# A change to a kernel

A Trainium2 kernel in raw Bass. Each change is traced through the code before it is run; then its result is given, and at the end why.

## The inputs

From the reference program:

~~~python
D_MODEL = 1024
BATCH = 1
SEQ = 512
DEPTH = 1
CHUNK = 64
EPS = 1e-6
NEG_INF = -1e30
ATT_HEADS = 8
ATT_HEAD_DIM = 64
ATT_WIDTH = ATT_HEADS * ATT_HEAD_DIM
LEFT_CHUNKS = 8
BAND_CHUNKS = LEFT_CHUNKS + 1
BAND = BAND_CHUNKS * CHUNK
REL_MAX = 128
REL_BUCKETS = (CHUNK - 1) + REL_MAX + 1
SSM_WIDTH = D_MODEL - ATT_WIDTH
SSM_GROUP = 16
SSM_GROUPS = SSM_WIDTH // SSM_GROUP
SSM_STATE = 64
MIX_WIDTH = ATT_WIDTH + SSM_WIDTH
IN_WIDTH = 3 * ATT_WIDTH + SSM_WIDTH
MEM_LEN = 256
MEM_HEADS = 4
MEM_HEAD_DIM = D_MODEL // MEM_HEADS
PEER_HEADS = 8
PEER_KEYS = 128
PEER_EXPERTS = PEER_KEYS * PEER_KEYS
PEER_TOPK = 16
PEER_QDIM = 256
PEER_BLOCK = 128
DEPTH_2 = 2
SSD_HEAD_DIM = 64
SSD_INNER = D_MODEL
SSD_HEADS = SSD_INNER // SSD_HEAD_DIM
SSD_GROUPS = 2
SSD_STATE = 128
SSD_CONV = 4
SSD_CHUNK = 128
SSD_XBC = SSD_INNER + 2 * SSD_GROUPS * SSD_STATE
MLA_HEADS = D_MODEL // 128
MLA_NOPE = 128
MLA_ROPE = 64
MLA_V = 128
MLA_Q_LORA = D_MODEL // 2
MLA_QBLOCK = 128
def setup_inputs(seed=0):
    out = dict(first_inputs(seed))
    for name, value in second_inputs(seed + 1).items():
        if name != "x":
            out[name + "_2"] = value
    return out
def setup_inputs(seed=0):
    import zlib
    import numpy as np
    out = dict(_drawn_inputs(seed))
    spreads = {}
    factors = {'att_q_g': 2.762,
     'ssm_lam_re': 33.251,
     'ssm_b_glu': 6.856,
     'norm_mem_g': 8.0,
     'norm_memkv_g': 7.022,
     'mem_q_g': 8.0,
     'mem_k_g': 8.0,
     'norm1_g_2': 3.117,
     'ssd_conv_b_2': 8.0,
     'ssd_d_2': 64.0,
     'ssd_norm_g_2': 23.997,
     'mla_q_norm_g_2': 8.0,
     'mla_kv_norm_g_2': 8.0,
     'gdn_norm_g_2': 8.0,
     'norm2_g_2': 2.867,
     'final_norm_g_2': 7.945}
    for name, (base, spread) in spreads.items():
        noise = np.random.default_rng([zlib.crc32(name.encode()), seed]).standard_normal(out[name].shape)
        drawn = base * np.exp(spread * noise) if base else spread * noise
        out[name] = jnp.asarray(drawn.astype(out[name].dtype))
    for name, factor in factors.items():
        out[name] = (out[name] * factor).astype(out[name].dtype)
    return out
~~~

## The kernel

This version passes the check below. Parts that the changes do not touch are left out, as marked.

~~~python
import math
from contextlib import ExitStack, contextmanager
import concourse.bass as bass
from concourse import mybir
F32 = mybir.dt.float32
F32R = mybir.dt.float32r
I32 = mybir.dt.int32
U32 = mybir.dt.uint32
ALU = mybir.AluOpType
ACT = mybir.ActivationFunctionType
AX = mybir.AxisListType
P = 128
T = 512
TT = T // P
# ... lines 15 to 52 left out
class Norm:
    NAMES = "squared_act squared_dve summed rooted inverse spread scaled high low"
    def __init__(self, nc, x, y, chunks, group, tools, width, gain, scratch, banks, pair=None, mean=True, parts=1):
        self.nc, self.x, self.chunks, self.group, self.width, self.gain = nc, x, chunks, group, width, gain
        self.scratch, self.banks, self.pair, self.mean, self.parts = scratch, banks, pair, mean, parts
# ... lines 58 to 67 left out
    def act(self, act, ahead=None):
# ... lines 69 to 76 left out
        if self.pair:
            for c in range(self.chunks):
                act.wait_ge(self.scaled, c + 1)
                nc.scalar.copy(self.pair[0](c), self.y(c)).then_inc(self.high, 1)
# ... lines 81 to 125 left out
class Split:
# ... lines 127 to 131 left out
    def act(self, act):
        for c in range(self.chunks):
            self.nc.scalar.copy(self.pair[0](c), self.x(c)).then_inc(self.high, 1)
# ... lines 135 to 153 left out
class Weights:
    def __init__(self, nc, held, ring):
        def sem(name):
            return held.enter_context(nc.semaphore(name))
# ... lines 158 to 169 left out
    def split_high(self, act, kc):
# ... lines 171 to 174 left out
        self.nc.scalar.copy(self.wH[:, g % 2, 0:kc * P], self.ring[:, g % SLOTS, 0:kc * P]).then_inc(self.high_made, 1)
    def wait_low(self, eng, g):
        eng.wait_ge(self.low_made[g % 2], g // 2 + 1)
    def split_low(self, eng, ops, kc, at=None):
# ... lines 179 to 182 left out
        ops.tensor_tensor(self.wL[:, g % 2, 0:kc * P], self.ring[:, g % SLOTS, 0:kc * P],
                          self.wH[:, g % 2, 0:kc * P].bitcast(F32), ALU.subtract).then_inc(self.low_made[g % 2], 1)
# ... lines 185 to 200 left out
class Fold:
    NAMES = "high low squared added summed rooted inverse"
    def __init__(self, nc, x, chunks, gain, pair, rstd, tools, spare, bank):
        self.nc, self.x, self.chunks, self.gain, self.pair, self.rstd, self.bank = nc, x, chunks, gain, pair, rstd, bank
        _, self.eps, _, _, self.ones = tools
# ... lines 206 to 212 left out
    def dve_split(self, dve):
        for c in range(self.chunks):
            dve.wait_ge(self.high, c + 1)
            self.nc.vector.scalar_tensor_tensor(self.pair[1](c), self.x(c), self.gain(c), self.pair[0](c).bitcast(F32), ALU.mult,
                                                ALU.subtract).then_inc(self.low, 1)
# ... lines 218 to 223 left out
    def dve_add(self, dve):
        for c in range(1, self.chunks):
# ... lines 226 to 228 left out
            self.nc.vector.tensor_tensor(self.rstd, self.rstd, self.squares(c), ALU.add).then_inc(self.added, 1)
    def pe_sum(self, pe):
        pe.wait_ge(self.added, self.chunks - 1)
        self.nc.tensor.matmul(self.bank[:, 0:self.n], self.ones, self.rstd, start=True, stop=True).then_inc(self.summed, 1)
# ... lines 233 to 240 left out
class Normalised:
# ... lines 242 to 246 left out
    def act(self, act, c):
        act.wait_ge(self.scaled, c + 1)
        self.nc.scalar.copy(self.pair[0](c), self.room(c)).then_inc(self.high, 1)
# ... lines 250 to 262 left out
def linears(nc, name, specs, weights, banks, pre=None, fold=None, fold_late=None, beside=None, spill=None, fill=None, ahead=None):
# ... lines 264 to 266 left out
    with stage(nc, " ".join(pre_names + step_names + [f"{name}_moved"])) as (block, *sems):
# ... lines 268 to 280 left out
        def run_steps(eng, which, i, only=None):
# ... lines 282 to 356 left out
        def _(eng):
            if pre:
                pre.pe(eng)
            for i, (sp, f) in enumerate(tiles):
# ... lines 361 to 367 left out
                for c in range(sp.kc):
                    if sp.fed and f == 0:
                        eng.wait_ge(sp.fed.low, c + 1)
                    half, w = (base + i) % 2, slice(c * P, (c + 1) * P)
# ... lines 372 to 437 left out
def linear_tokens(nc, name, w, at, x, kc, ring, banks, rows, out, aside=None):
# ... lines 439 to 458 left out
def rmsnorm(nc, name, x, y, chunks, group, tools, width, gain, scratch, banks, mean=True, parts=1, ahead=None):
    alone(nc, name, Norm(nc, x, y, chunks, group, tools, width, gain, scratch, banks, mean=mean, parts=parts), ahead)
# ... lines 461 to 479 left out
def attention(nc, name, heads, scores, keys, scale, bias, values, depth, place, out, banks, sc, pr, pt, stats, ident,
              aside=None):
    jobs = [(h, q) for h in range(heads) for q in range(TT)]
    with stage(nc, f"{name}_scored {name}_masked {name}_max {name}_exp {name}_inv {name}_probs {name}_turned "
# ... lines 484 to 491 left out
        def _(pe):
# ... lines 493 to 509 left out
            for j in range(len(jobs) + 3):
                if j < len(jobs):
                    h, q = jobs[j]
                    if j >= 3:
                        pe.wait_ge(masked, j - 2)
# ... lines 515 to 523 left out
        def _(dve):
# ... lines 525 to 532 left out
            for j, (h, q) in enumerate(jobs):
# ... lines 534 to 536 left out
                if b is None:
                    nc.vector.tensor_scalar(sc[:, j % 2, 0:w], score_banks[j % 3][:, 0:w], scale, None, ALU.mult).then_inc(masked, 1)
                else:
                    nc.vector.scalar_tensor_tensor(sc[:, j % 2, 0:w], score_banks[j % 3][:, 0:w], scale, b, ALU.mult, ALU.add)\
                        .then_inc(masked, 1)
                dve.wait_ge(masked, j + 1)
# ... lines 543 to 548 left out
        def _(act):
            def copy(j):
                h, q = jobs[j]
                act.wait_ge(turned, j + 1)
                if h >= 2 and q == 0:
                    act.wait_ge(mixed, h - 1)
                w = keys(q) * P
                nc.scalar.copy(pt[:, h % 2, 0:keys(q), q * P:(q + 1) * P],
                               banks[2 + j % 2][:, 0:w].rearrange("p (k n) -> p k n", n=P)).then_inc(copied, 1)
            def store(h):
                act.wait_ge(mixed, h + 1)
                nc.scalar.copy(out(h), banks[4 + h % 2][place(h), :]).then_inc(stored, 1)
# ... lines 561 to 582 left out
def double_angle(nc, link, s, c, tmp, times=3):
# ... lines 584 to 598 left out
def first_block(nc, dram, psum, hT, scratch, ring, weights, rstd, tools, spare, ident, iota):
    banks = [psum[:, b, :] for b in range(8)]
    with ExitStack() as held:
# ... lines 602 to 621 left out
        def mix():
            with ExitStack() as phase:
# ... lines 624 to 640 left out
                with ExitStack() as tables:
                    ssm = StateTables(nc, tables, mixT[:, 4:8, :], scratch)
                    with ExitStack() as att:
                        bias = att.enter_context(nc.sbuf_tensor("bias", [P, HEADS1, 512], F32))
                        ssm.prepare(dram, col, cols, bias)
                        def half(h):
# ... lines 647 to 714 left out
class StateTables:
    def __init__(self, nc, held, room, scratch):
        def sb(name, shape, dt=F32):
            return held.enter_context(nc.sbuf_tensor(name, shape, dt))
# ... lines 719 to 730 left out
    def prepare(self, dram, col, cols, bias):
        nc, power, cre, cim, c1, c2 = self.nc, self.power, self.cre, self.cim, self.c1, self.c2
        step, lre, mag, sn, cs, tmp, turns, fr, fi, den, zr_, th, aim = (self.par[:, i, :] for i in range(13))
        with stage(nc, "c_loaded step_done angles_ready exps_done sines_done dve_step bias_loaded bias_masked") as (
# ... lines 735 to 743 left out
            def _(pool):
                pool.wait_ge(bias_loaded, 16)
                nc.gpsimd.memset(bias[0:64, :, 448:512], NEG).then_inc(masked, 1)
# ... lines 747 to 799 left out
        link = Chain(eng, step)
# ... lines 801 to 815 left out
def state_space(nc, tables, col, uT, banks, scratch, ring):
# ... lines 817 to 820 left out
    with stage(nc, "b_ready turned_in scanned products y_ready y_summed y_activated dve_step pool_step") as (
# ... lines 822 to 843 left out
        def _(dve):
            v = nc.vector
            link = Chain(dve, dve_step)
            for i in range(N):
# ... lines 848 to 860 left out
                v.tensor_tensor_scan(w[:, 3, :], m, w[:, 1, :], 0.0, ALU.mult, ALU.add).then_inc(scanned, 1)
# ... lines 862 to 921 left out
def experts(nc, dram, hT, folded, scaled_to, rstd, weights, scratch, banks, ident, iota):
    with ExitStack() as held:
        def sb(name, shape, dt=F32):
            return held.enter_context(nc.sbuf_tensor(name, shape, dt))
# ... lines 926 to 942 left out
def choose_and_dot(nc, dram, weights, xnH, xnL, iota, room, qT, keys, hT, scratch, banks, ident):
# ... lines 944 to 947 left out
    with ExitStack() as held:
        def sb(name, shape, dt=F32):
            return held.enter_context(nc.sbuf_tensor(name, shape, dt))
# ... lines 951 to 968 left out
        with stage(nc, "spilled scored kept dve_step logits exps gates_ready turned laid hot used tokens_done block_filled "
# ... lines 970 to 1003 left out
            def _(pe):
# ... lines 1005 to 1013 left out
                def dot(n, c0=0, c1=DC):
# ... lines 1015 to 1018 left out
                    for c in range(c0, c1):
                        half, w = (base + n) % 2, slice(c * P, (c + 1) * P)
# ... lines 1021 to 1049 left out
            def _(act):
# ... lines 1051 to 1069 left out
                for t in range(TT):
# ... lines 1071 to 1076 left out
                    for k, dst in enumerate((first, second, gateT)):
                        nc.scalar.copy(dst[:, t * P:(t + 1) * P], banks[6][:, k * P:(k + 1) * P]).then_inc(laid, 1)
# ... lines 1079 to 1093 left out
            def _(dve):
# ... lines 1095 to 1112 left out
                def choose(t):
# ... lines 1114 to 1131 left out
                    v.tensor_tensor(gate, top[:], top[:, :, 0:1].to_broadcast([P, PH, TOP]), ALU.subtract).then_inc(logits, 1)
# ... lines 1133 to 1174 left out
def combine(nc, dram, weights, fetched, hT, banks):
# ... lines 1176 to 1178 left out
    with ExitStack() as held:
        def sb(name, shape, dt=F32):
            return held.enter_context(nc.sbuf_tensor(name, shape, dt))
        aH, aL = sb("act_high", [P, 2, T], F32R), sb("act_low", [P, 2, T], F32R)
        with stage(nc, "weighed act_high_ready act_low_ready summed added refilled") as (
# ... lines 1184 to 1199 left out
            def _(act):
                for n in range(PK):
# ... lines 1202 to 1204 left out
                    nc.scalar.copy(aH[:, n % 2, :], A[:, n % HELD, :]).then_inc(act_high, 1)
# ... lines 1206 to 1208 left out
            def _(pe):
                for n in range(PK):
                    weights.wait_low(pe, base + n)
                    pe.wait_ge(act_low, n + 1)
                    half = (base + n) % 2
                    for d in range(DC):
                        w = slice(d * P, (d + 1) * P)
                        last = product(nc, banks[d], weights.wH[:, half, w], weights.wL[:, half, w], aH[:, n % 2, :], aL[:, n % 2, :],
# ... lines 1217 to 1221 left out
            def _(dve):
# ... lines 1223 to 1228 left out
                for n in range(PK):
# ... lines 1230 to 1232 left out
                    v.tensor_tensor(aL[:, n % 2, :], A[:, n % HELD, :], aH[:, n % 2, :].bitcast(F32), ALU.subtract).then_inc(act_low, 1)
                    if 0 < n and n + 1 < PK:
                        weights.split_low(dve, v, DC)
                dve.wait_ge(refilled, 16)
                for d in range(DC):
                    if d < DC - 1:
                        dve.wait_ge(summed, d + 1)
# ... lines 1240 to 1247 stand in the diff
DT_ROWS, BETA_ROWS, A_ROWS = 0, 32, 64
SSD_HEADS, GDN_HEADS = 16, 8
GDN_SCALE = 128 ** -0.5
def rope_tables(nc, dram, const, cosT, sinT, vecs, scratch, ahead):
# ... lines 1252 to 1254 left out
    with stage(nc, "positions_loaded reduced sines_done dve_step") as (block, loaded, reduced, sines, dve_step):
# ... lines 1256 to 1266 left out
        def _(dve):
# ... lines 1268 to 1270 left out
            link(nc.vector.tensor_scalar(ang, ang, const[:, CONST["inv_freq"][0]:CONST["inv_freq"][0] + 1], None, ALU.mult))
# ... lines 1272 to 1280 left out
def conv_steps(nc, xp, weight, bias, acc, rstd):
    def tile(f, k=0):
        return xp[:, bass.ds(f, 1), k:k + T].squeeze(1)
    def first_tap(f, ps, s):
        if bias is None:
            return nc.vector.tensor_scalar(acc[s], tile(f, 3), weight(f, 3), None, ALU.mult)
        return nc.vector.tensor_scalar(acc[s], tile(f, 3), weight(f, 3), bias(f), ALU.mult, ALU.add)
    def tap(k):
        return lambda f, ps, s: nc.vector.scalar_tensor_tensor(acc[s], tile(f, k), weight(f, k), acc[s], ALU.mult, ALU.add)
# ... lines 1290 to 1292 left out
def second_block(nc, dram, psum, hT, scratch, ring, weights, rstd, tools, spare, ones, ident):
    banks = [psum[:, b, :] for b in range(8)]
    with ExitStack() as held:
        def sb(name, shape, dt=F32):
            return held.enter_context(nc.sbuf_tensor(name, shape, dt))
        const = sb("consts_sb", [P, whole(CONST_N)])[:, 0:CONST_N]
        cosT = sb("cosT", [P, T])
        sinT = sb("sinT", [P, T])
        vecs = sb("vec2", [P, LAYERS, whole(VEC2_N)])[:, :, 0:VEC2_N]
        small = sb("small", [P, T])
# ... lines 1303 to 1308 stand in the diff
        acc = [scratch[:, s, :] for s in range(SLOTS)]
        rope_tables(nc, dram, const, cosT[:], sinT[:], vecs, scratch, Ahead(weights, dram["w_gdn_qkv"], 0))
        def col(name, k=0):
            return vec[:, bass.ds(VEC2[name][0] + k, 1)]
        def cst(name, k=0, n=None):
            a, w = CONST[name]
            return const[:, a + k:a + (k + n if n else w)]
# ... lines 1316 to 1321 left out
        def parts_of(src, high, low):
            return [("act", False, lambda f, ps, s: nc.scalar.copy(part(high, f), part(src, f))),
                    ("dve", False, lambda f, ps, s: nc.vector.tensor_tensor(part(low, f), part(src, f), part(high, f).bitcast(F32),
                                                                            ALU.subtract))]
# ... lines 1326 to 1393 left out
def narrow_rows(nc, small, cum, smallN, cumN, col, ones, banks, ident, scratch):
    x, neg_abs, e, rate = scratch[:, 7, :], scratch[:, 1, :], scratch[:, 2, :], scratch[:, 3, 0:1]
    with stage(nc, "shifted magnitude logs rates beta_ready dve_step rows_ready turned copied") as (
# ... lines 1397 to 1405 left out
        def _(act):
# ... lines 1407 to 1412 left out
            for n, dst in enumerate((smallN, cumN)):
                act.wait_ge(turned, n + 1)
                nc.scalar.copy(dst[:].rearrange("p a b -> p (a b)"), banks[2 + n]).then_inc(copied, 1)
        @block.vector
        def _(dve):
# ... lines 1418 to 1421 left out
            link(v.memset(cum[:], 0.0))
# ... lines 1423 to 1425 left out
            link(v.scalar_tensor_tensor(x, x, 0.0, e, ALU.max, ALU.add))
            v.tensor_copy(small[0:32, :], x[0:32, :])
            v.tensor_copy(small[64:128, :], x[64:128, :])
            link(v.tensor_scalar(e, x, rate, -1.0, ALU.mult, ALU.mult))
# ... lines 1430 to 1438 stand in the diff
    return nc.tensor.matmul(bank, ident[rows, base + h:base + h + 1].to_broadcast([32, P]), src[rows, :], start=True, stop=True)
def wide(ap):
    return ap.unsqueeze(1).to_broadcast([ap.shape[0], TT, P])
def tiles4(bank):
    return bank.rearrange("p (t n) -> p t n", n=P)
def duality(nc, dram, layer, xn, yT, z_steps, small, cum, smallN, cumN, col, cst, ones, ring, weights, rstd, banks, ident, scratch, acc):
    with ExitStack() as held:
        def sb(name, shape, dt=F32):
            return held.enter_context(nc.sbuf_tensor(f"{name}_{layer}", shape, dt))
        xp = sb("ssd_xbc", [P, whole(12 * (T + 3))])[:, 0:12 * (T + 3)].rearrange("p (c n) -> p c n", n=T + 3)
        with stage(nc, "ssd_zeroed") as (block, zeroed):
            @block.vector
            def _(dve):
                nc.vector.memset(xp[:, :, 0:3], 0.0)
        linears(nc, "ssd_in", [Linear("ssd_xbc", dram["w_ssd_xbc"], layer * 12, 12, DC, xn, conv_steps(
            nc, xp, lambda f, k: col("conv_ssd", f * 4 + k), lambda f: col("conv_ssd_b", f), acc, rstd), lag=True),
# ... lines 1455 to 1463 left out
        chunk_ends = tiles4(cum[0:32, :])[:, :, P - 1:P].squeeze(2)
        with stage(nc, "turned scaled b_turned b_copied cb_done cb_copied row_spread last_copied exps dve_step ends_ready") as (
                block, turned, scaled, b_turned, b_copied, cb_done, cb_copied, spread, last_copied, exps, dve_step, ends):
            @block.tensor
            def _(pe):
                for j in range(8):
                    t, half = divmod(j, 2)
# ... lines 1471 to 1483 left out
                for h in range(SSD_HEADS):
                    last = nc.tensor.matmul(banks[6][:, h * TT:(h + 1) * TT], ident[0:32, h:h + 1].to_broadcast([32, P]),
                                            chunk_ends, start=True, stop=True)
                last.then_inc(spread, 1)
            @block.scalar
            def _(act):
                for g in range(2):
                    act.wait_ge(b_turned, g + 1)
                    nc.scalar.copy(Bn[:, g], tiles4(banks[2 + g])).then_inc(b_copied, 1)
                    act.wait_ge(cb_done, g + 1)
                    nc.scalar.copy(CBT[:, g], tiles4(banks[4 + g])).then_inc(cb_copied, 1)
                act.wait_ge(spread, 1)
                nc.scalar.copy(last_cum[:].rearrange("p h t -> p (h t)"), banks[6][:, 0:SSD_HEADS * TT]).then_inc(last_copied, 1)
# ... lines 1497 to 1501 left out
            def _(dve):
                v = nc.vector
                link = Chain(dve, dve_step)
                for j in range(8):
                    t, half = divmod(j, 2)
                    dve.wait_ge(turned, j + 1)
                    v.tensor_tensor(xdt[:, t, 512 * half:512 * half + 512].rearrange("p (h d) -> p h d", d=64),
                                    banks[j % 2].rearrange("p (h d) -> p h d", d=64),
                                    bc(smallN[:, t, 8 * half:8 * half + 8], 64), ALU.mult).then_inc(scaled, 1)
# ... lines 1511 to 1543 left out
        with stage(nc, "row_spread differences masked exps weighted c_scaled y_done y_stored") as (
                block, spread, differences, masked, exps, weighted, c_scaled, y_done, y_stored):
            @block.tensor
            def _(pe):
                def row_of(h):
                    if h >= 4:
                        pe.wait_ge(exps, 2 * (h - 3))
                    spread_row(nc, row_banks[h % 4], cum, DT_ROWS, h, ident).then_inc(spread, 1)
# ... lines 1552 to 1568 left out
            def _(dve):
# ... lines 1570 to 1576 left out
                def differ(h):
# ... lines 1578 to 1580 left out
                    v.tensor_tensor(tiles4(L[:, h % 4]), tiles4(row_banks[h % 4]), cumN[:, :, h:h + 1].to_broadcast([P, TT, P]),
                                    ALU.subtract).then_inc(differences, 1)
                    dve.wait_ge(differences, h + 1)
                    v.tensor_tensor(tiles4(L[:, h % 4]), tiles4(L[:, h % 4]), wide(cst("neg128")), ALU.add).then_inc(masked, 1)
                differ(0)
                differ(1)
                for h in range(SSD_HEADS):
# ... lines 1588 to 1590 left out
                    v.tensor_tensor(tiles4(L[:, h % 4]), tiles4(L[:, h % 4]), CBT[:, h // 8], ALU.mult).then_inc(weighted, 1)
# ... lines 1592 to 1595 left out
            def _(act):
                for h in range(SSD_HEADS):
# ... lines 1598 to 1601 left out
                    act.wait_ge(masked, h + 1)
                    nc.scalar.activation(L[:, h % 4, :], L[:, h % 4, :], ACT.Exp).then_inc(exps, 1)
            @block.gpsimd
            def _(pool):
                for h in range(SSD_HEADS):
                    pool.wait_ge(exps, 2 * h + 1)
                    nc.gpsimd.tensor_tensor(CE[:, h % 4, :], CE[:, h % 4, :], xp[:, 10 + h // 8, 0:T], ALU.mult).then_inc(c_scaled, 1)
def latent_attention(nc, dram, layer, c8, yT, col, cst, ones, ring, banks, ident, scratch, tools, spare, cosT, sinT):
    def into(dst):
        return lambda nc, f, ps: nc.scalar.copy(part(dst, f), ps)
    with ExitStack() as held:
        def sb(name, shape, dt=F32):
            return held.enter_context(nc.sbuf_tensor(f"{name}_{layer}", shape, dt))
# ... lines 1615 to 1652 left out
def delta_rule(nc, dram, psum, layer, yT, small, cum, smallN, cumN, col, cst, ones, ring, weights, rstd, banks, ident, scratch, tools,
               spare, xn, fold, acc, hT):
    B4 = 4
    with ExitStack() as held:
        def sb(name, shape, dt=F32):
            return held.enter_context(nc.sbuf_tensor(f"{name}_{layer}", shape, dt))
        xp = sb("gdn_qkv", [P, whole(16 * (T + 3))])[:, 0:16 * (T + 3)].rearrange("p (c n) -> p c n", n=T + 3)
# ... lines 1660 to 1667 left out
        linears(nc, "gdn_in", [
            Linear("gdn_qkv", dram["w_gdn_qkv"], layer * 16, 16, DC, xn,
                   conv_steps(nc, xp, lambda f, k: col("conv_gdn", f * 4 + k), None, acc, rstd), fed=fold, lag=True),
            Linear("narrow", dram["w_narrow"], layer, 1, DC, xn, [("dve", True, narrow_scaled), ("dve", False, narrow_biased)])],
            weights, banks, fold=fold, spill=(dram["stream"], hT[:].rearrange("p c n -> p (c n)")))
        narrow_rows(nc, small, cum, smallN, cumN, col, ones, banks, ident, scratch)
        rmsnorm(nc, "gdn_l2", lambda c: xp[:, c, 0:T], lambda c: xp[:, c, 0:T], 8, 1, tools, 1.0, None,
                lambda c: scratch[:, c, :], banks, mean=False)
        acT = sb("gdn_acT", [P, B4, TT, P])
        qg = sb("gdn_qg", [P, B4, T])
        kd = sb("gdn_kd", [P, B4, TT, P])
        uN = yT[:].rearrange("p c (t n) -> p c t n", n=P)[:, 0:4]
        wT = yT[:, 4:8, :]
        AT = scratch[:].rearrange("p c (t n) -> p c t n", n=P)[:, 0:4]
        Tn = scratch[:].rearrange("p c (t n) -> p c t n", n=P)[:, 4:8]
        Tt = sb("gdn_Tt", [P, B4, TT, P])
        vb = sb("gdn_vb", [P, B4, TT, P])
        kb = sb("gdn_kb", [P, B4, TT, P])
        ring4 = ring[:].rearrange("p s (a t n) -> p s a t n", t=TT, n=P)
        Dm = [ring4[:, 0, 0], ring4[:, 0, 1]]
        eg = [ring4[:, 1, 0], ring4[:, 1, 1]]
        am = [ring4[:, 2, 0], ring4[:, 2, 1]]
        Wb = [ring4[:, 3, 0], ring4[:, 3, 1]]
# ... lines 1691 to 1697 stand in the diff
            heads = [4 * hb + x for x in range(B4)]
            g0 = A_ROWS + 4 * hb
            b0 = BETA_ROWS + 4 * hb
            with stage(nc, "products_done differ masked exps ends_done dve_step banks_used ends_exp") as (
                    block, products, differ, masked, exps, ends, dve_step, used, ends_exp):
                @block.tensor
                def _(pe):
                    for x, h in enumerate(heads):
# ... lines 1706 to 1708 left out
                        q_, k_ = xp[:, h // 2, :], xp[:, 4 + h // 2, :]
                        spread_row(nc, banks[b], cum, A_ROWS, h, ident)
                        spread_row(nc, banks[b + 1], small, BETA_ROWS, h, ident)
                        for n, r in ((2, q_), (3, k_)):
                            for t in range(TT):
                                s = slice(t * P, (t + 1) * P)
# ... lines 1715 to 1717 left out
                def _(dve):
                    v = nc.vector
                    link = Chain(dve, dve_step)
                    for x, h in enumerate(heads):
                        b = 4 * (x % 2)
                        dve.wait_ge(products, x + 1)
# ... lines 1724 to 1742 stand in the diff
                    v.tensor_tensor(kbs, kbs, smallN[:, :, b0:b0 + B4], ALU.mult)
                @block.scalar
                def _(act):
                    for x in range(B4):
                        act.wait_ge(ends, x + 1)
                        if x >= 2:
                            act.wait_ge(used, x - 1)
                        nc.scalar.activation(eg[x % 2], tiles4(banks[4 * (x % 2)]), ACT.Exp).then_inc(exps, 1)
                        act.wait_ge(masked, x + 1)
                        nc.scalar.activation(Dm[x % 2], Dm[x % 2], ACT.Exp).then_inc(exps, 1)
                    act.wait_ge(ends, B4)
                    nc.scalar.activation(g_end, g_end, ACT.Exp).then_inc(ends_exp, 1)
                    nc.scalar.activation(g_last[:], g_last[:], ACT.Exp).then_inc(ends_exp, 1)
                    nc.scalar.activation(kbs, cumN[:, :, g0:g0 + B4], ACT.Exp).then_inc(ends_exp, 1)
            with stage(nc, "turned scaled dve_step t_ready t_turned t_copied") as (
                    block, turned, scaled, dve_step, t_ready, t_turned, t_copied):
                @block.tensor
                def _(pe):
                    for x, h in enumerate(heads):
# ... lines 1762 to 1764 left out
                        for n, c in enumerate((8 + h, 4 + h // 2)):
                            for t in range(TT):
                                s = slice(t * P, (t + 1) * P)
                                last = nc.tensor.transpose(banks[b + n][:, s], xp[:, c, s], ident)
                        last.then_inc(turned, 1)
                    for x in range(B4):
# ... lines 1771 to 1775 left out
                def _(dve):
                    v = nc.vector
                    link = Chain(dve, dve_step)
                    for x, h in enumerate(heads):
                        b = 2 * (x % 2)
                        dve.wait_ge(turned, x + 1)
                        v.tensor_tensor(vb[:, x], tiles4(banks[b]), smallN[:, :, BETA_ROWS + h:BETA_ROWS + h + 1].to_broadcast([P, TT, P]), ALU.mult)
                        v.tensor_tensor(kb[:, x], tiles4(banks[b + 1]), kbs[:, :, x:x + 1].to_broadcast([P, TT, P]), ALU.mult)
                        v.tensor_tensor(kd[:, x], tiles4(banks[b + 1]), bc(g_end[:, x, :], P), ALU.mult).then_inc(scaled, 1)
                    for x in range(B4):
                        link(v.tensor_tensor(Tt[:, x], AT[:, x], wide(cst("level", 0, P)), ALU.mult))
                        v.tensor_tensor(Tt[:, x], wide(ident), Tt[:, x], ALU.subtract).then_inc(t_ready, 1)
                @block.scalar
                def _(act):
# ... lines 1790 to 1796 stand in the diff
                def _(pool):
                    for j, (k, x) in enumerate(jobs):
                        if j >= 2:
                            pool.wait_ge(w_done, j - 1)
                        nc.gpsimd.tensor_tensor(am[j % 2], AT[:, x], wide(cst("level", k * P, P)), ALU.mult).then_inc(level_ready, 1)
                @block.tensor
                def _(pe):
                    def w(j):
                        k, x = jobs[j]
# ... lines 1806 to 1814 left out
                    for j, (k, x) in enumerate(jobs):
                        if j + 1 < len(jobs):
                            w(j + 1)
                        pe.wait_ge(w_copied, j + 1)
                        if j >= 2:
                            pe.wait_ge(updated, j - 1)
# ... lines 1821 to 1827 stand in the diff
                def _(act):
                    for j in range(len(jobs)):
                        act.wait_ge(w_done, j + 1)
                        if j >= 2:
                            act.wait_ge(v_done, j - 1)
                        nc.scalar.copy(Wb[j % 2], tiles4(banks[j % 2])).then_inc(w_copied, 1)
                @block.vector
                def _(dve):
# ... lines 1836 to 1842 stand in the diff
                @block.tensor
                def _(pe):
                    for x in range(B4):
                        if x >= 2:
                            pe.wait_ge(u_copied, x - 1)
                            pe.wait_ge(w_copied, x - 1)
                        for t in range(TT):
                            s = slice(t * P, (t + 1) * P)
# ... lines 1851 to 1854 left out
                def _(act):
                    for x in range(B4):
                        act.wait_ge(solved, x + 1)
                        nc.scalar.copy(uN[:, x], tiles4(banks[x % 2])).then_inc(u_copied, 1)
                @block.vector
                def _(dve):
                    for x in range(B4):
                        dve.wait_ge(solved, x + 1)
                        nc.vector.tensor_copy(wT[:, x, :], banks[2 + x % 2]).then_inc(w_copied, 1)
            with stage(nc, "state_ready ws_done v_new_ready o_done ds_done o_copied decayed") as (
# ... lines 1865 to 1912 stand in the diff
    with ExitStack() as held:
        def sb(name, shape, dt=F32):
            return held.enter_context(nc.sbuf_tensor(name, shape, dt))
        psum = held.enter_context(nc.psum_tensor("banks", [P, 8, 512], F32))
# ... lines 1917 to 1920 left out
        ones = sb("ones", [P, P])
# ... lines 1922 to 1928 left out
        tools = (roots, eps, ident[:], columns, ones[:])
# ... lines 1930 to 1950 left out
        banks = [psum[:, b, :] for b in range(8)]
# ... lines 1952 to 1982 left out
def _layout_first(a):
# ... lines 1984 to 2010 left out
    parts = dict(mix_g=_cols(a["norm_mix_g"][0]), att_q_g=_cols(np.tile(a["att_q_g"][0], 2)),
# ... lines 2012 to 2020 left out
def _layout_second(a):
# ... lines 2022 to 2024 left out
    both = lambda f: np.concatenate([f(l) for l in range(LAYERS)])
# ... lines 2026 to 2032 left out
    def narrow(l):
        w = np.zeros((D, P), np.float32)
        w[:, DT_ROWS:DT_ROWS + 16] = part(l, 2)
        w[:, BETA_ROWS:BETA_ROWS + 8] = part(l, 8)
        w[:, A_ROWS:A_ROWS + 8] = part(l, 9)
        return _tiles(w)
    d["w_narrow"] = both(narrow)
    def mla_in(l):
        kr = part(l, 5)
        return _tiles(np.concatenate([part(l, 3), part(l, 4), np.tile(kr[:, 0:32], (1, 4)), np.tile(kr[:, 32:64], (1, 4))], axis=1))
    d["w_mla_in"] = both(mla_in)
    def uq(l):
        w = a["mla_w_uq"][l].reshape(512, 8, 192)
        return _tiles(np.concatenate([w[:, :, n0:n1].reshape(512, -1) for n0, n1 in ((0, 128), (128, 160), (160, 192))], axis=1))
# ... lines 2047 to 2050 left out
    for n, src in (("w_ssd_out", "w_ssd_out"), ("w_mla_out", "w_mla_out"), ("w_gdn_out", "w_gdn_out"), ("w_mix", "w_out"),
                   ("w_up", "w_up")):
        d[n] = both(lambda l: _tiles(a[src][l]))
    d["w_down"] = both(lambda l: np.ascontiguousarray(
        _tiles(a["w_down"][l]).reshape(8, P, 4, 1024).transpose(2, 0, 1, 3)).reshape(32, P, 1024))
# ... lines 2056 to 2065 stand in the diff
    def vec(l):
        conv = lambda w: w.reshape(4, -1, P).transpose(2, 1, 0).reshape(P, -1)
        small = np.zeros((2, P, 1), np.float32)
        small[0, DT_ROWS:DT_ROWS + 16, 0], small[0, A_ROWS:A_ROWS + 8, 0] = a["ssd_dt_bias"][l], a["gdn_dt_bias"][l]
        small[1, DT_ROWS:DT_ROWS + 16, 0], small[1, A_ROWS:A_ROWS + 8, 0] = a["ssd_a_log"][l], a["gdn_a_log"][l]
        parts = dict(norm1=_cols(a["norm1_g"][l]), conv_ssd=conv(a["ssd_conv_w"][l]), conv_ssd_b=_cols(a["ssd_conv_b"][l]),
                     small_b=small[0], a_log=small[1], ssd_d=_cols(np.repeat(a["ssd_d"][l], 64)), ssd_g=_cols(a["ssd_norm_g"][l]),
                     mla_q_g=_cols(a["mla_q_norm_g"][l]), mla_kv_g=_cols(a["mla_kv_norm_g"][l]), conv_gdn=conv(a["gdn_conv_w"][l]),
                     gdn_g=_cols(a["gdn_norm_g"][l]), norm2=_cols(a["norm2_g"][l]))
        assert list(parts) == list(VEC2)
        return np.concatenate(list(parts.values()), axis=1)
    d["vec2"] = np.stack([vec(l) for l in range(LAYERS)])
    d["final_g"] = _cols(a["final_norm_g"])
    return d
def layout(a):
    import numpy as np
    a = {n: np.asarray(v) for n, v in a.items()}
    d = _layout_first(a)
    d.update(_layout_second(a))
    return {n: np.ascontiguousarray(v) for n, v in d.items()}
def kernel(**inputs):
    import numpy as np
# ... lines 2088 to 2100 left out
~~~

## The check

Each version is built for the chip and then run in the instruction-level simulator with its race detector on. The run must end, and the outputs must be finite and agree with the reference within bounds. A version can fail by a data race, a semaphore race, a deadlock, NaN or inf, wrong values, a read of memory that it has not written, or a refusal by the build. The simulator fills memory that was never written with NaN and refuses most reads of bytes that still belong to an earlier tile.

## Change 1, to the kernel above

~~~diff
--- before.py
+++ after.py
@@ -1240,8 +1240,9 @@
                     else:
                         dve.wait_ge(weights.used, base + PK)
                     v.tensor_tensor(hT[:, d, :], hT[:, d, :], banks[d], ALU.add).then_inc(added, 1)
-CONST = dict(neg128=(0, 128), neg64=(128, 128), strict64=(256, 128), level=(384, 768), causal=(1152, 512), inv_freq=(1664, 1))
-CONST_N = 1665
+LEVELS = 7
+CONST = dict(neg128=(0, 128), level=(128, 896), causal=(1024, 512), inv_freq=(1536, 1))
+CONST_N = 1537
 VEC2 = dict(norm1=(0, 8), conv_ssd=(8, 48), conv_ssd_b=(56, 12), small_b=(68, 1), a_log=(69, 1), ssd_d=(70, 8),
             ssd_g=(78, 8), mla_q_g=(86, 4), mla_kv_g=(90, 2), conv_gdn=(92, 64), gdn_g=(156, 1), norm2=(157, 8))
 VEC2_N = 165
@@ -1303,6 +1304,7 @@
         cum = sb("cum", [P, T])
         smallN = sb("smallN", [P, TT, P])
         cumN = sb("cumN", [P, TT, P])
+        sb("x_offset", [P, 96])
         xH = sb("x_high", [P, DC, T], F32R)
         xL = sb("x_low", [P, DC, T], F32R)
         xn = (chunks_of(xH), chunks_of(xL))
@@ -1430,9 +1432,9 @@
             for t in range(TT):
                 s = slice(t * P, (t + 1) * P)
                 v.tensor_tensor_scan(cum[0:32, s], ones[0:32, :], e[0:32, s], 0.0, ALU.mult, ALU.add)
-            for t in range(2 * TT):
-                s = slice(t * 64, (t + 1) * 64)
-                last = v.tensor_tensor_scan(cum[64:96, s], ones[64:96, 0:64], e[64:96, s], 0.0, ALU.mult, ALU.add)
+            for t in range(TT):
+                s = slice(t * P, (t + 1) * P)
+                last = v.tensor_tensor_scan(cum[64:96, s], ones[64:96, :], e[64:96, s], 0.0, ALU.mult, ALU.add)
             last.then_inc(rows_ready, 1)
 def spread_row(nc, bank, src, base, h, ident):
     rows = slice(base, base + 32)
@@ -1691,7 +1693,7 @@
         S = spare[:, 0, :].rearrange("p (x n) -> p x n", n=P)
         Sd = spare[:, 1, :].rearrange("p (x n) -> p x n", n=P)
         vn = sb("gdn_vn", [P, B4, P])
-        g_last = sb("gdn_last", [P, B4, 8])
+        g_last = sb("gdn_last", [P, 2 * B4, TT])[:, 0:B4]
         g_end = sb("gdn_end", [P, 2 * B4, TT])[:, 0:B4]
         kbs = sb("gdn_kbs", [P, 2 * TT, B4])[:, 0:TT]
         for hb in range(2):
@@ -1724,19 +1726,16 @@
                         v.tensor_tensor(Dm[x % 2], tiles4(banks[b]), cumN[:, :, A_ROWS + h:A_ROWS + h + 1].to_broadcast([P, TT, P]),
                                         ALU.subtract).then_inc(differ, 1)
                         dve.wait_ge(differ, x + 1)
-                        v.tensor_tensor(Dm[x % 2], Dm[x % 2], wide(cst("neg64")), ALU.add).then_inc(masked, 1)
-                        v.tensor_copy(g_last[:, x, :], banks[b].rearrange("p (c n) -> p c n", n=64)[:, :, 63:64].squeeze(2))
-                        t_ = tiles4(banks[b])
-                        v.tensor_copy(g_end[0:64, x, :], t_[0:64, :, 63:64].squeeze(2))
-                        link(v.tensor_copy(g_end[64:128, x, :], t_[64:128, :, 127:128].squeeze(2)))
-                        v.tensor_tensor(g_end[:, x, :], g_end[:, x, :], cumN[:, :, A_ROWS + h:A_ROWS + h + 1].squeeze(2), ALU.subtract)\
+                        v.tensor_tensor(Dm[x % 2], Dm[x % 2], wide(cst("neg128")), ALU.add).then_inc(masked, 1)
+                        chunk_ends = tiles4(banks[b])[:, :, P - 1:P].squeeze(2)
+                        v.tensor_copy(g_last[:, x, :], chunk_ends)
+                        v.tensor_tensor(g_end[:, x, :], chunk_ends, cumN[:, :, A_ROWS + h:A_ROWS + h + 1].squeeze(2), ALU.subtract)\
                             .then_inc(ends, 1)
                         dve.wait_ge(exps, 2 * x + 2)
                         v.scalar_tensor_tensor(acT[:, x].rearrange("p t n -> p (t n)"), banks[b + 2], GDN_SCALE,
                                                Dm[x % 2].rearrange("p t n -> p (t n)"), ALU.mult, ALU.mult)
                         link(v.tensor_tensor(AT[:, x], tiles4(banks[b + 3]), Dm[x % 2], ALU.mult))
-                        link(v.tensor_tensor(AT[:, x], AT[:, x], tiles4(banks[b + 1]), ALU.mult))
-                        link(v.tensor_tensor(AT[:, x], AT[:, x], wide(cst("strict64")), ALU.mult))
+                        v.tensor_tensor(AT[:, x], AT[:, x], tiles4(banks[b + 1]), ALU.mult)
                         v.scalar_tensor_tensor(qg[:, x, :], xp[:, h // 2, 0:T], GDN_SCALE, eg[x % 2].rearrange("p t n -> p (t n)"),
                                                ALU.mult, ALU.mult).then_inc(used, 1)
                     dve.wait_ge(ends_exp, 3)
@@ -1790,7 +1789,7 @@
                     for x in range(B4):
                         act.wait_ge(t_turned, x + 1)
                         nc.scalar.copy(Tn[:, x], tiles4(banks[4 + x])).then_inc(t_copied, 1)
-            jobs = [(k, x) for k in range(1, 6) for x in range(B4)]
+            jobs = [(k, x) for k in range(1, LEVELS) for x in range(B4)]
             with stage(nc, "level_ready w_done w_copied v_done half_updated updated") as (
                     block, level_ready, w_done, w_copied, v_done, half_updated, updated):
                 @block.gpsimd
@@ -1821,7 +1820,7 @@
                         for t in range(TT):
                             s = slice(t * P, (t + 1) * P)
                             last = nc.tensor.matmul(banks[2 + j % 2][:, s], Wb[j % 2][:, t, :], Tt[:, x, t, :], start=True, stop=True)
-                            if k < 5:
+                            if k < LEVELS - 1:
                                 last = nc.tensor.matmul(banks[4 + j % 2][:, s], Tt[:, x, t, :], Wb[j % 2][:, t, :], start=True, stop=True)
                         last.then_inc(v_done, 1)
                 @block.scalar
@@ -1836,7 +1835,7 @@
                     for j, (k, x) in enumerate(jobs):
                         dve.wait_ge(v_done, j + 1)
                         last = nc.vector.tensor_tensor(Tt[:, x], Tt[:, x], tiles4(banks[2 + j % 2]), ALU.subtract)
-                        if k < 5:
+                        if k < LEVELS - 1:
                             last = nc.vector.tensor_tensor(Tn[:, x], Tn[:, x], tiles4(banks[4 + j % 2]), ALU.subtract)
                         last.then_inc(updated, 1)
             with stage(nc, "solved u_copied w_copied") as (block, solved, u_copied, w_copied):
@@ -1865,48 +1864,46 @@
                     block, state_ready, ws_done, v_new, o_done, ds_done, o_copied, decayed):
                 @block.tensor
                 def _(pe):
-                    for c in range(8):
-                        t, half = divmod(c, 2)
-                        r = slice(64 * half, 64 * half + 64)
-                        s = slice(64 * c, 64 * c + 64)
+                    for c in range(TT):
+                        s, o = slice(P * c, P * c + P), slice(P * (c % 2), P * (c % 2) + P)
                         pe.wait_ge(state_ready, c + 1)
                         for x in range(B4):
-                            last = nc.tensor.matmul(banks[0][r, x * P:(x + 1) * P], wT[:, x, s], S[:, x, :], start=True, stop=True)
+                            last = nc.tensor.matmul(banks[0][:, x * P:(x + 1) * P], wT[:, x, s], S[:, x, :], start=True, stop=True)
                         last.then_inc(ws_done, 1)
-                        if c >= 1:
-                            pe.wait_ge(o_copied, c)
+                        if c >= 2:
+                            pe.wait_ge(o_copied, c - 1)
                         for x in range(B4):
-                            nc.tensor.matmul(banks[4 + x][:, 0:64], S[:, x, :], qg[:, x, s], start=True, stop=False)
+                            nc.tensor.matmul(banks[4 + x][:, o], S[:, x, :], qg[:, x, s], start=True, stop=False)
                         pe.wait_ge(v_new, c + 1)
+                        if c < TT - 1:
+                            for x in range(B4):
+                                last = nc.tensor.matmul(banks[2][:, x * P:(x + 1) * P], kd[:, x, c, :], vn[:, x, :], start=True, stop=True)
+                            last.then_inc(ds_done, 1)
                         for x in range(B4):
-                            last = nc.tensor.matmul(banks[2][:, x * P:(x + 1) * P], kd[r, x, t, :], vn[r, x, :], start=True, stop=True)
-                        last.then_inc(ds_done, 1)
-                        for x in range(B4):
-                            last = nc.tensor.matmul(banks[4 + x][:, 0:64], vn[r, x, :], acT[r, x, t, 64 * half:64 * half + 64],
-                                                    start=False, stop=True)
+                            last = nc.tensor.matmul(banks[4 + x][:, o], vn[:, x, :], acT[:, x, c, :], start=False, stop=True)
                         last.then_inc(o_done, 1)
                 @block.vector
                 def _(dve):
                     v = nc.vector
                     v.memset(S[:], 0.0).then_inc(state_ready, 1)
-                    dve.wait_ge(state_ready, 1)
-                    for c in range(8):
-                        t, half = divmod(c, 2)
-                        r = slice(64 * half, 64 * half + 64)
+                    for c in range(TT):
                         dve.wait_ge(ws_done, c + 1)
-                        v.tensor_tensor(vn[r], uN[r, :, t, :], banks[0][r, :].rearrange("p (x n) -> p x n", n=P), ALU.subtract)\
+                        if c:
+                            dve.wait_ge(o_done, c)
+                        v.tensor_tensor(vn[:], uN[:, :, c, :], banks[0].rearrange("p (x n) -> p x n", n=P), ALU.subtract)\
                             .then_inc(v_new, 1)
-                        v.tensor_tensor(Sd[:], S[:], g_last[:, :, c:c + 1].to_broadcast([P, B4, P]), ALU.mult).then_inc(decayed, 1)
-                        dve.wait_ge(decayed, c + 1)
-                        dve.wait_ge(ds_done, c + 1)
-                        v.tensor_tensor(S[:], Sd[:], banks[2].rearrange("p (x n) -> p x n", n=P), ALU.add).then_inc(state_ready, 1)
-                        dve.wait_ge(state_ready, c + 2)
+                        if c < TT - 1:
+                            dve.wait_ge(state_ready, c + 1)
+                            v.tensor_tensor(Sd[:], S[:], g_last[:, :, c:c + 1].to_broadcast([P, B4, P]), ALU.mult).then_inc(decayed, 1)
+                            dve.wait_ge(decayed, c + 1)
+                            dve.wait_ge(ds_done, c + 1)
+                            v.tensor_tensor(S[:], Sd[:], banks[2].rearrange("p (x n) -> p x n", n=P), ALU.add).then_inc(state_ready, 1)
                 @block.scalar
                 def _(act):
-                    for c in range(8):
+                    for c in range(TT):
                         act.wait_ge(o_done, c + 1)
-                        nc.scalar.copy(xp[:, 8 + 4 * hb:12 + 4 * hb, 64 * c:64 * c + 64],
-                                       psum[:, 4:8, 0:64]).then_inc(o_copied, 1)
+                        nc.scalar.copy(xp[:, 8 + 4 * hb:12 + 4 * hb, P * c:P * c + P],
+                                       psum[:, 4:8, P * (c % 2):P * (c % 2) + P]).then_inc(o_copied, 1)
         rmsnorm(nc, "gdn_norm", lambda c: xp[:, 8 + c, 0:T], lambda c: yT[:, c, :], 8, 1, tools, P, lambda c: col("gdn_g"),
                 lambda c: scratch[:, c, :], banks, ahead=Ahead(weights, dram["w_gdn_z"], layer * 8))
 def program(nc, dram, out):
@@ -2056,10 +2053,9 @@
     d["positions"] = np.tile(a["positions"].reshape(1, T), (P, 1))
     m, l = np.arange(P)[:, None], np.arange(P)[None, :]
     neg = lambda keep: np.where(keep, 0.0, NEG)
-    levels = [((m ^ l) >= 1 << k) & ((m ^ l) < 2 << k) & (l > m) for k in range(6)]
+    levels = [((m ^ l) >= 1 << k) & ((m ^ l) < 2 << k) & (l > m) for k in range(LEVELS)]
     inv = 10000.0 ** (-np.arange(0, 64, 2, dtype=np.float32) / np.float32(64))
-    parts = dict(neg128=neg(l >= m), neg64=neg((l >= m) & (l // 64 == m // 64)), strict64=(l > m) & (l // 64 == m // 64),
-                 level=np.concatenate(levels, axis=1), causal=np.concatenate([np.zeros((P, 384)), neg(l <= m)], axis=1),
+    parts = dict(neg128=neg(l >= m), level=np.concatenate(levels, axis=1), causal=np.concatenate([np.zeros((P, 384)), neg(l <= m)], axis=1),
                  inv_freq=np.tile(inv, 4)[:, None])
     assert list(parts) == list(CONST)
     d["consts"] = np.concatenate([np.asarray(v, np.float32) for v in parts.values()], axis=1)
~~~

### Trace

1. The hunks in order.
- `CONST` drops `neg64` and `strict64`; `level` grows to 896 columns; `LEVELS = 7`; `CONST_N = 1537`.
- An unused SBUF tensor `x_offset` of `[P, 96]`.
- The scan into `cum[64:96]` runs over 4 chunks of 128 instead of 8 of 64.
- `g_last` becomes `[P, 8, 4][:, 0:4]`.
- First delta stage, DVE: `neg128` mask, `chunk_ends` read from `banks[b]`, the `strict64` multiply removed, three `link` calls reduced to one. Touches `g_last`, `g_end`, `AT`, `ends`, `used`.
- `jobs` runs k = 1..6; `k < 5` becomes `k < LEVELS - 1` on PE and DVE.
- State stage: 4 trips; banks 0, 2, 4..7; `o` alternates columns; `state_ready`, `ws_done`, `v_new`, `o_done`, `ds_done`, `o_copied`, `decayed`.
- Host constants follow `CONST`.

2. Constants. Widths 128 + 7·128 + 512 + 1 = 1537, offsets 0, 128, 1024, 1536, and the order matches `list(CONST)`. The last read `cst("level", 6 * P, P)` covers columns 896..1023, just below `causal`. Space: `const` shrinks by about 512 bytes a partition, `x_offset` adds 384, and `g_last` stays at 32 floats.

3. Scan. `ones[64:96, :]` and `e[64:96, s]` are both 32 × 128 and both start in partition 64. `rows_ready` still gets one increment.

4. First stage, gates. `chunk_ends` is `[P, 4]`, matching `g_last[:, x, :]` and `g_end[:, x, :]`. Each op has one PSUM input. The old link guarded `g_end` written then read on DVE; now `g_end` is written once and not read back there. Can ACT's in-place `Exp` on `g_last` overtake the copy? It waits `ends >= B4`, raised by the DVE instruction after the last copy, an arrangement the diff keeps, and the Trainium skill ("PSUM — Partial Sum Buffer") gives the VectorE queue as strict FIFO. ACT's read of `banks[4 * (x % 2)]` waits `ends >= x + 1`, after DVE's reads of that bank. All of `g_last[:, 0:4]` is written before the `Exp`.

5. First stage, `AT`. The first multiply is linked, so the second reads it after a wait. The second is now unlinked. Is `AT[:, x]` read again in this stage? No: the next instruction writes `qg`, and trip x + 1 touches another slice. The next reader is `AT[:, x] * level 0` in the following stage. `used` rises on the `qg` instruction issued after the read of `banks[b + 1]`. The PE waits for bank reuse are left out.

6. Does `AT` still need `strict64`? The printed readers are `Tt = AT * cst("level", 0, P)` and `am = AT * cst("level", k * P, P)`. Every level has `l > m` and `m ^ l >= 1`, so the diagonal is removed. Levels 0..6 cover `m ^ l` from 1 to 127, every strict pair of a 128 chunk. Below the diagonal `Dm` is `exp(x + NEG)`, zero. Kept entries are `cum[l] - cum[m]` with `l >= m`, sums of `-x * rate`, with x a softplus; a rate formed from `a_log` by `Exp` (lines left out) makes them at most 0, so a longer chunk only underflows. `AT` stays finite and the mask product holds no NaN.

7. Level stage. There are 24 jobs in place of 20; the printed waits go by j alone: pool `w_done >= j - 1`, ACT `v_done >= j - 1`, PE `updated >= j - 1`. At j = 20..23, k = 6 and only `Tt` is updated, as the last level must; `Tn` is updated through k = 5. The body of `w(j)` is left out.

8. State stage, counts. `state_ready`: memset gives 1, trips c = 0..2 give 2, 3, 4; PE waits 1..4. `ds_done` and `decayed` reach 3, waited 1..3. `ws_done`, `v_new`, `o_done` reach 4. `o_copied` is waited at 1 (c = 2) and 2 (c = 3). Every wait is met; DVE's `o_done >= c` depends only on `v_new >= c`, already given.

9. State stage, SBUF. `vn` rewritten at c: readers are the `kd` and `acT` matmuls of c − 1, closed by `dve.wait_ge(o_done, c)`. `S` read by the `Sd` multiply: `dve.wait_ge(state_ready, c + 1)`. `S` rewritten at c: PE's readers (`ws`, and `S.T @ qg`) precede the `ds_done` matmul, and the Trainium skill ("TensorE: Matmul & The Clock Gate") states that matmuls end in program order. `Sd` rewritten at c follows `state_ready >= c + 1`, the add that read it. Bank 0 rewritten at c + 1 follows `state_ready >= c + 2`; DVE waited `ds_done >= c + 1`, behind `v_new`. Bank 2 rewritten at c + 1 follows the same `state_ready` wait.

10. State stage, banks 4..7. Before, PE waited `o_copied >= c` ahead of `start=True` into `banks[4 + x]`, so ACT had left the bank. Now the wait is `if c >= 2: pe.wait_ge(o_copied, c - 1)`. Trip 0: PE writes columns 0..127 of banks 4..7 and raises `o_done` to 1; ACT then copies `psum[:, 4:8, 0:128]`. Trip 1: PE waits `state_ready >= 2`, writes bank 0, and with no wait on `o_copied` writes `banks[4 + x][:, 128:256]`. Does anything order that after ACT's copy 0? `state_ready` = 2 comes from DVE after `ds_done >= 1`; DVE waits on no ACT semaphore, and `o_copied` is read only by PE. No line orders them. Trip 2 waits `o_copied >= 1` and writes columns 0..127 while copy 1 of 128..255 is unordered; trip 3 waits 2 while copy 2 is unordered.

11. Is that a fault with disjoint columns? `psum` is `[P, 8, 512]` float32, so columns 0..255 of `banks[4 + x]` lie in one 2 KiB bank, and both accesses span all 128 partitions. The Trainium skill ("PSUM — Partial Sum Buffer") states that a TensorE write and a ScalarE read on one bank and quadrant collide even at disjoint columns, and that guarding must be by bank, not address. The overlap is also likely in time: ACT's copy of 512 elements starts at `o_done`, while DVE's add, which can start slightly earlier at `ds_done`, releases PE through only four matmuls into bank 0. Byte reuse alone is guarded: columns of c are rewritten after copy c − 2.

12. Accumulation flags. Each bank 4 + x holds one open group: `start=True` on `S.T @ qg`, `start=False` on `vn.T @ acT` at the same columns; the matmuls between go to bank 2. The start clears bits, not data, so the other half keeps its values. Shapes: `wT[:, x, s]` is 128 × 128, `kd[:, x, c, :]` and `acT[:, x, c, :]` full tiles; ACT's copy is `[P, 4, 128]` on both sides, ending at column 511 of `xp`.

13. Weighing. Constants, counts, shapes and the algebra of the 128 chunk close, so neither a refusal, a deadlock nor wrong values follows from the printed lines. One fault remains: at c = 1 the PE write to banks 4..7 is unordered against ACT's read of the same banks, on every schedule. A detector that compared bytes alone would let it through; the check counts a bank conflict as a data race. The forecast is a data race in the state stage, first met at hb = 0, c = 1.

Verdict before the run: it fails with a data race (chance of passing: 27 in 100).

### Result

The version failed with a data race.

~~~text
PsumBankConflict: PSUM bank conflict (core 0): Activation READ(banks) and the earlier PE WRITE(banks) both use PSUM bank 4, partitions 0-31, and nothing orders them: the earlier instruction is PE instruction #9998 and engine Activation is only synchronized with PE instructions through #9993.
Prior Instruction I-22347 :  PE Matmult out=[dt.float32@banks_set+2176:[[4096, 128], [1, 128]]] in=[dt.float32@gdn_qg_0_set+128:[[2048, 128], [1, 128]], dt.float32@spare_set:[[1024, 128], [1, 128]]] start_tensor_calc=True stop_tensor_calc=False tile_size=(128, 128) tile_position=(0, 0) 
Current Instruction I-22426 : ACT TensorCopy wait:S[o_done]>=1 out=[dt.float32@gdn_qkv_0_set+4120:[[8256, 128], [515, 4], [1, 128]]] in=[dt.float32@banks_set+2048:[[4096, 128], [512, 4], [1, 128]]]  update:S[o_copied]++1
~~~

## Trying a fix

Step 10 found it. PE #9998 writes `banks+2176`, column 128 of bank 4, at c = 1; the ACT copy of c = 0, waiting `o_done >= 1`, reads from `banks+2048`. PE must wait for `o_copied >= c` before each trip's first write to banks 4..7.

~~~diff
--- before.py
+++ after.py
@@ -1871,6 +1871,6 @@
                             last = nc.tensor.matmul(banks[0][:, x * P:(x + 1) * P], wT[:, x, s], S[:, x, :], start=True, stop=True)
                         last.then_inc(ws_done, 1)
-                        if c >= 2:
-                            pe.wait_ge(o_copied, c - 1)
+                        if c >= 1:
+                            pe.wait_ge(o_copied, c)
                         for x in range(B4):
                             nc.tensor.matmul(banks[4 + x][:, o], S[:, x, :], qg[:, x, s], start=True, stop=False)
~~~

PE now waits for `o_copied` at 1, 2 and 3 in trips 1, 2 and 3, so each copy leaves banks 4..7 before the next group opens. No deadlock follows: copy c - 1 needs only `o_done >= c`, raised by the previous trip. The next ACT increment needs an `o_done` issued after the wait. The chunk of 128 and its four trips stay. The remaining risk is a hidden later fault or numerical error from the longer chunk, as this run stopped at c = 1. Chance of passing: 86 in 100.

The patched version passed the check.

The run confirms that the restored wait closes the conflict and that no deadlock, second race or wrong value lay behind it in the check; the patched version was not run on a chip. It cures the fault. It gives up the overlap of a copy with the next trip's writes to banks 4..7, so alternating columns no longer buys any. DVE could instead wait `o_copied >= c + 1` before its add raises `state_ready`, which would hold `banks[0]` back too.

## Why change 1 failed

The rule that decides the case comes from the PSUM page cited in step 11: two engines must be ordered per bank and quadrant, even at disjoint columns. In the earlier kernel `if c >= 1: pe.wait_ge(o_copied, c)` provided this order.

The fault is real on a chip too: the same page reports `PSUM_COLLISION`, status 1004, and mostly wrong data for the reader when such accesses overlap in time.

The trace in hindsight. Steps 10 and 11 decided it: they found the unguarded write and applied the bank rule.

Step 1 is false in "three `link` calls reduced to one": the old lines held four (the `g_end` copy and three on `AT`), and one remains. Step 8 is false in "depends only on `v_new >= c`": at c = 3, PE's trip 2 also waits `o_copied >= 1` before it raises `o_done` to 3. That wait is met, so no deadlock follows.

Steps 5 and 7 rested on left-out lines (PE's bank waits, `w(j)`), and step 6 on the unseen `rate`. Step 4 rested on FIFO queue order. The trace named no second fault, and the run showed none. The patched version keeps the constants, the seven levels and the removal of `strict64` as they were, so its pass bears out the outcome of steps 2, 6 and 7, for the simulator and its inputs only.

To carry over. When a change double-buffers a matmul output by alternating columns and relaxes the wait on the evacuating copy, check whether both halves lie in one PSUM bank and quadrant. If they do, the PE write must still be ordered after the previous trip's copy, by its own wait or through another engine's.
